# A change to a kernel

A Trainium2 kernel in raw Bass for eight cores. Each change is traced through the code before it is run; then its result is given, and at the end why.

## The inputs

From the reference program:

~~~python
D_MODEL = 1024
BATCH = 1
SEQ = 1024
DEPTH = 1
EPS = 1e-6
CONV_DIM = 512
CONV_WIDTH = 31
NSA_HEADS = 8
NSA_KV_HEADS = 2
HEAD_DIM = 64
NSA_GROUP = NSA_HEADS // NSA_KV_HEADS
NSA_Q_DIM = NSA_HEADS * HEAD_DIM
NSA_KV_DIM = NSA_KV_HEADS * HEAD_DIM
CMP_LEN = 32
CMP_STRIDE = 16
CMP_HIDDEN = 128
SEL_BLOCK = 64
SEL_TOPK = 16
WINDOW = 512
Q_BLOCK = 128
FORCE_SCORE = 1e4
LRU_DIM = 512
LRU_HEADS = 8
LRU_BLOCK = LRU_DIM // LRU_HEADS
LRU_CONV_WIDTH = 4
LRU_C = 8.0
FFN_DIM = ((-(-8 * D_MODEL // 3)) + 255) // 256 * 256
IN_SIZES = [2 * CONV_DIM, NSA_Q_DIM, 6 * NSA_KV_DIM, 3 * NSA_HEADS, LRU_DIM, LRU_DIM]
IN_DIM = sum(IN_SIZES)
IN_SPLITS = [int(v) for v in np.cumsum(IN_SIZES)[:-1]]
N_BRANCH = 3
kernel_name = "hybrid_conv_nsa_rglru_adaln"
~~~

The reference program's inputs, by name, type and shape, before any split over the cores:

~~~text
x: float32 [1, 1024, 1024]
c: float32 [1, 1024]
w_mod: float32 [1, 1024, 6144]
b_mod: float32 [1, 6144]
norm_mix: float32 [1, 1024]
norm_ffn: float32 [1, 1024]
w_in: float32 [1, 1024, 3352]
conv_w_dw: float32 [1, 31, 512]
conv_b_dw: float32 [1, 512]
conv_ln_g: float32 [1, 512]
conv_ln_b: float32 [1, 512]
conv_w_out: float32 [1, 512, 1024]
nsa_pe_k: float32 [1, 32, 64]
nsa_w_ck1: float32 [1, 2048, 128]
nsa_w_ck2: float32 [1, 128, 64]
nsa_pe_v: float32 [1, 32, 64]
nsa_w_cv1: float32 [1, 2048, 128]
nsa_w_cv2: float32 [1, 128, 64]
nsa_w_out: float32 [1, 512, 1024]
lru_w_conv: float32 [1, 4, 512]
lru_b_conv: float32 [1, 512]
lru_w_a: float32 [1, 8, 64, 64]
lru_b_a: float32 [1, 512]
lru_w_x: float32 [1, 8, 64, 64]
lru_b_x: float32 [1, 512]
lru_lam: float32 [1, 512]
lru_w_out: float32 [1, 512, 1024]
w_merge: float32 [1, 1024, 3072]
b_merge: float32 [1, 3072]
w_out: float32 [1, 1024, 1024]
w_ffn_in: float32 [1, 1024, 5632]
w_ffn_out: float32 [1, 2816, 1024]
final_norm: float32 [1024]
~~~

## The kernel

This version passes the check below. Parts that the changes do not touch are left out, as marked.

~~~python
from contextlib import ExitStack
import numpy as np
import concourse.bass as bass
from concourse import mybir
F32 = mybir.dt.float32
F32R = mybir.dt.float32r
ALU = mybir.AluOpType
ACT = mybir.ActivationFunctionType
NCORES = 8
P = 128
S = 1024
D = 1024
KT = D // P
NB = S // P
OWN = S - P
HW = 512
# ... lines 17 to 19 left out
TAPS = 31
HALO = TAPS - 1
NCV = P + HALO
LTAPS = 4
HD = 64
HEADS = 8
GROUP = 4
CMP_LEN, CMP_STRIDE = 32, 16
NL = CMP_LEN // 2
NCMP = (S - CMP_LEN) // CMP_STRIDE + 1
WIN = 512
KW = WIN + P
# ... lines 32 to 38 left out
C_KV = C_Q + HEADS * HD
# ... lines 40 to 44 left out
COL = {}
_n = 0
for _name, _len in (("valid", NB), ("keep", NB), ("b_sc0", KT), ("b_sh0", KT), ("norm_mix", KT), ("b_sc2", KT),
                    ("b_sh2", KT), ("b_g1", KT), ("b_g2", KT), ("norm_ffn", KT), ("conv_b", CC), ("ln_g", CC), ("ln_b", CC), ("lru_b", CC),
                    ("lru_ba", CC), ("lru_bx", CC), ("lam", CC), ("conv_w", CC * TAPS), ("lru_w", CC * LTAPS),
                    ("pe_k", NL), ("pe_v", NL)):
    COL[_name] = (_n, _len)
    _n += _len
# ... lines 53 to 61 stand in the diff
UNITS += [f"wo{h}{k}" for h in range(2) for k in QK]
for _i in range(NF + 2):
    if _i < NF:
        UNITS += [f"fi{_i}{k}" for k in QK]
    if _i >= 2:
        UNITS += [f"fo{_i - 2}{f}" for f in range(2)]
AT = {name: u for u, name in enumerate(UNITS)}
WHOLE = ("w1", "mod", "g", "a", "lg", "q", "out_", "wo")
SPLIT = [u for u, name in enumerate(UNITS) if not name.startswith(WHOLE)]
PE_USED = np.cumsum([not name.startswith("mod") for name in UNITS]).tolist()
# ... lines 72 to 74 left out
    slot, before, count, last = {}, {}, {}, {}
# ... lines 76 to 86 left out
        last[i] = u
    return slot, before, count
RAW_SLOT, RAW_BEFORE, RAW_COUNT = slots(range(len(UNITS)), NRL, NRLX, True)
HI_SLOT, HI_BEFORE, _ = slots(SPLIT, NHI, NHIX, False)
MOD_REST = (("sc2", 4), ("sh2", 3), ("g1", 2), ("g2", 5))
NMP = 3
def build(nc):
    def dram(name, shape, kind="ExternalInput"):
        return nc.dram_tensor(name, shape, F32, kind=kind).ap()
    x_d = dram("x", [S, D])
# ... lines 97 to 108 left out
    with ctx:
# ... lines 110 to 114 left out
        flat = PS[:].rearrange("p b n -> p (b n)")
        HH = at("HH", [P, KT, S], F32R, 0)
        HL = at("HL", [P, KT, S], F32R, 32)
# ... lines 118 to 132 left out
        RA = at("RA", [P, S], F32, 152)
        RI = at("RI", [P, S], F32, 156)
        VST = at("VST", [P, S], F32, 166.5)
        VWT = at("VWT", [P, KW], F32, 170.5)
        V = at("V", [P, NB + KW // P, P], F32, 173)
        ST = at("ST", [P, NL, NCMP], F32, 179.5)
        ST2 = at("ST2", [P, NL, 2 * NCMP + 1], F32, 183.5)
# ... lines 140 to 144 left out
        CVI = at("CVI", [P, CC, NCV], F32, 128)
        CACC = at("CACC", [P, CC, P], F32, 130.5)
        HS = at("HS", [P, CC, P], F32, 201.25)
        OWNW = at("OWNW", [P, KT, NCV], F32, 116)
# ... lines 149 to 153 left out
        KALL = at("KALL", [P, S + KW], F32, 160)
# ... lines 155 to 163 left out
        MP = [at(f"MP{i}", [P, D], F32, kb) for i, kb in enumerate((42.5, 46.5, 145))]
        DIAG = [at("DIAG1", [P, KT, P], F32, 50.5), at("DIAG2", [P, KT, P], F32, 54.5)]
# ... lines 166 to 168 left out
        CSQ = at("CSQ", [P, CC, P], F32, 142)
# ... lines 170 to 185 left out
        CO = 203.25
        IDENT = at("IDENT", [P, P], F32, CO)
# ... lines 188 to 196 left out
        def col(name, i=0, n=1):
            a = COL[name][0] + i
            return COLS[:, a:a + n]
# ... lines 200 to 205 left out
        ROWOK, CB, QSC = sm(72, 1), sm(73, 2), sm(76, 4)
        NM, DEN, RR = [sm(80, 3), sm(83, 3)], [sm(86, 3), sm(89, 3)], [sm(92, 3), sm(95, 3)]
        GSC2, GSH2 = sm(100, 8), sm(108, 8)
        NEGB = sm(116, 8)
        SQ2 = sm(124, 4)
        GCOL = [sm(40, 8), sm(48, 8)]
# ... lines 212 to 226 left out
        mp_loaded = [sem(f"mp_loaded{i}") for i in range(NMP)]
        wax_loaded = [sem(f"wax_loaded{i}") for i in range(2)]
        class Chain:
            def __init__(c, eng, sm_):
                c.eng, c.s, c.n = eng, sm_, 0
            def link(c, ins):
                c.n += 1
                ins.then_inc(c.s, 1)
                c.eng.wait_ge(c.s, c.n)
        def unit_used(name):
            return s["w_mm"], PE_USED[AT[name]]
        def slot_free(eng, name, before):
            u = AT[name]
            if u in before:
                last = UNITS[before[u]]
                if last.startswith("mod"):
                    eng.wait_ge(s["mp_used"], KT * int(last[3]) + int(last[4]) + 1)
                else:
                    eng.wait_ge(*unit_used(last))
            elif u >= AT["fi00"]:
                eng.wait_ge(*unit_used("out_nsa11"))
        def raw(name):
            i = RAW_SLOT[AT[name]]
            return RAWU[:, i, :] if i < NRL else RAWX[:, i - NRL, :]
# ... lines 251 to 256 left out
        def wait_raw(eng, name):
            eng.wait_ge(raw_loaded[RAW_SLOT[AT[name]]], 16 * RAW_COUNT[AT[name]])
        def make_hi(act, name):
            wait_raw(act, name)
            slot_free(act, name, HI_BEFORE)
            act.activation(high_half(name), raw(name), ACT.Copy).then_inc(s["w_hi"], 1)
        def make_low(dve, name):
            u = AT[name]
            dve.wait_ge(s["w_hi"], SPLIT.index(u) + 1)
            dve.tensor_tensor(low_half(name), raw(name), high_half(name).bitcast(F32),
# ... lines 267 to 275 left out
        def positions(half):
            return slice(half * HW, (half + 1) * HW)
        def x_banks(i):
            b = 2 * ((i + 3) % 4)
            return flat[:, HW * b:HW * (b + 2)].rearrange("p (k n) -> p k n", k=KT)
        NST = HEADS
        TILES = [(0, k, P * k) for k in range(NB)] + [(1, k, S + P * k) for k in range(KW // P)] + [(2, 0, S + KW)]
# ... lines 283 to 285 left out
        for u in range(NST):
# ... lines 287 to 292 left out
        OI[NST - 1] = _t
        FILL = [[("gate", "lru", 0)], [("gate", "lru", 1)], [("gate", "conv", 0)], [("gate", "conv", 1)],
                [("gate", "nsa", 0)], [("gate", "nsa", 1)],
                [("out", "lru", 0), ("out", "lru", 1)], [("out", "conv", 0), ("out", "conv", 1)]]
        FILL_AT = {}
        for step in FILL:
            for job in step:
                FILL_AT[job] = len(FILL_AT)
# ... lines 301 to 311 stand in the diff
            sp.dma_start(COLS[:], cols_d).then_inc(s["cols_loaded"], 16)
            x_t = x_d.rearrange("(t p) d -> t p d", p=P)
            def load_x(i):
                if i >= 4:
                    sp.wait_ge(x_loaded[i % 4], 16 * (i // 4))
                sp.dma_start(X[:, i, :], x_t[i]).then_inc(x_loaded[i % 4], 16)
            def load_mod0(n):
                if n >= NWM:
                    sp.wait_ge(s["wm_used"], n - NWM + 1)
                if n >= 4:
                    sp.wait_ge(wm_loaded[n % 4], 16 * (n // 4))
                sp.dma_start(WM[:, n % NWM], mod0_d[n // 2, n % 2]).then_inc(wm_loaded[n % 4], 16)
            def load_unit(name):
                slot_free(sp, name, RAW_BEFORE)
                src = modr_d[int(name[3]), int(name[4])] if name.startswith("mod") else units_d[PE_USED[AT[name]] - 1]
                sp.dma_start(raw(name), src).then_inc(raw_loaded[RAW_SLOT[AT[name]]], 16)
            def load_wax(c):
                if c >= 2:
# ... lines 330 to 338 stand in the diff
            def load_b_merge(n):
                if n:
                    sp.wait_ge(s["fill_used"], FILL_AT["gate", BRANCH[n - 1], 1] + 1)
                else:
                    sp.wait_ge(*unit_used("a3"))
                    sp.wait_ge(s["own_ready"], 1)
                sp.dma_start(BM[:], bmerge_d[n].partition_broadcast(P)).then_inc(s["bm_loaded"], 16)
            sp.dma_start(CROW[0:1, :], c_d.unsqueeze(0)).then_inc(s["c_loaded"], 16)
            for i in range(NB):
                load_x(i)
            load_unit("lx0")
            for k in range(KT):
                if k and k % 2 == 0:
                    load_unit(f"lx{k // 2}")
                load_mod0(2 * k)
                load_mod0(2 * k + 1)
            sp.dma_start(W2[:].rearrange("p a b -> p (a b)"), w2_d).then_inc(s["w2_loaded"], 16)
            load_wax(0)
            load_wax(1)
            for u in range(AT["kc"], AT["q0"]):
                load_unit(UNITS[u])
                if UNITS[u] in ("w1k1", "g1"):
                    load_wax(2 + (UNITS[u] == "g1"))
            sp.wait_ge(s["vt_mm"], 2)
            sp.dma_start(WG[:].rearrange("p k n -> p (k n)"), wgate_d).then_inc(s["wg_loaded"], 16)
            for k in QK:
                load_unit(f"q{k}")
            sp.wait_ge(*unit_used("a3"))
            sp.wait_ge(s["own_ready"], 1)
            load_b_merge(0)
            fill_units = UNITS[AT["gate_lru00"]:AT["out_nsa00"]]
            for name in fill_units[0:8]:
# ... lines 371 to 381 stand in the diff
                    load_b_merge((u + 1) // 2)
            sp.wait_ge(s["att_mx"], NST)
            sp.dma_start(XO[:], x_t[NB - 1]).then_inc(s["xo_loaded"], 16)
            for u in range(AT["wo00"], len(UNITS)):
                load_unit(UNITS[u])
            sp.wait_ge(*unit_used("wo13"))
            sp.dma_start(FNB[:], fnorm_d.partition_broadcast(P)).then_inc(s["fn_loaded"], 16)
            for h in range(2):
                sp.wait_ge(s["fin_row"], h + 1)
                sp.dma_start(out_d[:, h * HW:(h + 1) * HW], OUTR[:, h * HW:(h + 1) * HW]).then_inc(s["out_stored"], 16)
            sp.wait_ge(s["out_stored"], 32)
        @block.gpsimd
        def _(pool):
            step = Chain(pool, s["const_step"])
            step.link(pool.memset(IDENT[:], 0.0))
            pool.affine_select(out=IDENT[:], in_=IDENT[:], compare_op=ALU.not_equal, fill=1.0, base=0,
# ... lines 398 to 402 left out
            for j in range(GROUP):
                for g in range(2):
                    made.link(pool.memset(QSC[g * HD:(g + 1) * HD, j:j + 1], HD ** -0.5 / SLOPES[4 * g + j]))
# ... lines 406 to 408 left out
            for o, n, b in ((BS[:], [[1, S]], -OWN), (BW[:], [[1, KW]], -WIN), (BC[:, 0:NCMP], [[CMP_STRIDE, NCMP]], CMP_LEN - 1 - OWN)):
# ... lines 410 to 415 left out
        def _(act):
            hi = lambda name: make_hi(act, name)
# ... lines 418 to 425 left out
            def turned_x(i):
                act.wait_ge(s["xt_mm"], i + 1)
                act.activation(XT[:, :, i * P:(i + 1) * P], x_banks(i), ACT.Copy).then_inc(s["xt_out_act"], 1)
# ... lines 429 to 451 left out
            for k in range(1, KT):
# ... lines 453 to 455 left out
                modulate(k, slice(0, S), 2)
            hi("kc")
            hi("vc")
# ... lines 459 to 461 left out
            for c in range(CC):
                if c < CC - 1:
                    act.wait_ge(s["lx_mm"], c + 1)
                else:
                    act.wait_ge(*unit_used("lx3"))
                for half in range(2):
                    last = act.activation(LXT[:, c, positions(half)], PS[:, c + 4 * half, :], ACT.Copy)
                last.then_inc(s["lx_out"], 1)
            def put(dst, bank, n, done, out):
                act.wait_ge(*done)
                act.activation(dst, flat[:, HW * bank:HW * bank + n], ACT.Copy).then_inc(s[out], 1)
            def put_window(dst, done, out):
                act.wait_ge(*done)
                act.activation(dst.rearrange("p (h n) -> p h n", h=2), PS[:, 4:6, 0:KW // 2], ACT.Copy).then_inc(s[out], 1)
            def lru_r(c):
                act.wait_ge(s["r_mm"], c + 1)
                if c == 0:
                    act.wait_ge(s["halved"], 1)
                if c:
                    act.wait_ge(s["lru_done"], c)
                act.activation(RA[:], PS[:, 6:8, :], ACT.Tanh, bias=col("lru_ba", c), scale=0.5).then_inc(s["r_out"], 1)
            def lru_i(c):
                act.wait_ge(s["i_mm"], c + 1)
                act.activation(RI[:], PS[:, 6:8, :], ACT.Tanh, bias=col("lru_bx", c), scale=0.5).then_inc(s["i_out"], 1)
                act.wait_ge(s["r_out"], c + 1)
                act.wait_ge(s["sp_ready"], 2)
                act.activation(LXT[:, c, :], RA[:], ACT.Tanh, bias=SP4[:, c:c + 1], scale=SP4[:, c:c + 1]).then_inc(s["lru_tanh"], 1)
                act.activation(RA[:], RA[:], ACT.Exp, bias=NSP4[:, c:c + 1], scale=NSP4[:, c:c + 1]).then_inc(s["lru_exp"], 1)
# ... lines 490 to 495 stand in the diff
                    o = 1 - g
                    act.dma_start(ST2[o * HD:(o + 1) * HD, :, g * NCMP:(g + 1) * NCMP], ST[g * HD:(g + 1) * HD]).then_inc(s["st_crossed"], 16)
            def hidden(a):
                b = 2 * a
                act.wait_ge(*unit_used("w1" + "kv"[a] + "1"))
                act.activation(CB[:, a:a + 1], PS[:, b, 2 * NCMP:2 * NCMP + 1], ACT.Copy).then_inc(s["cb_ready"], 1)
                act.wait_ge(s["cb_ready"], a + 1)
                if a:
                    act.wait_ge(s["cout_mm"], 1)
                act.activation(HID[:], PS[:, b, 0:2 * NCMP].rearrange("p (g n) -> p g n", g=2), ACT.Gelu_apprx_tanh,
                               bias=CB[:, a:a + 1]).then_inc(s["hid_ready"], 1)
            def gate_sigmoid(n):
                act.wait_ge(*unit_used(f"g{2 * n + 1}"))
                if n == 0:
                    act.wait_ge(s["vw_out"], 1)
                a = (0, 5)[n] * HW
                act.activation(SG[:, 2 * n:2 * n + 2, :].rearrange("p c n -> p (c n)"), flat[:, a:a + 2 * NCV], ACT.Tanh, scale=0.5).then_inc(s["g_out"], 1)
            def keep_v(n):
                act.wait_ge(s["vt_mm"], n + 1)
                if n == 0:
                    act.activation(V[:, 0:NB, :], PS[:, 4:6, :], ACT.Copy).then_inc(s["vt_out"], 1)
# ... lines 517 to 548 stand in the diff
            lru_root(3)
            gate_sigmoid(1)
            act.wait_ge(*unit_used("a3"))
            act.wait_ge(s["own_ready"], 1)
            put(LGTOK[:], 0, HW, unit_used("lg3"), "lg_out")
            act.wait_ge(s["lru_done"], CC)
            act.activation(KH[:], KALL[:], ACT.Copy).then_inc(s["att_hi"], 1)
            act.wait_ge(s["lgt_mm"], 1)
            act.activation(LGG[:].rearrange("p a b -> p (a b)"), PS[:, 4, :], ACT.Gelu_apprx_tanh).then_inc(s["lg_gelu"], 1)
            put(QTOK[:], 2, HW, unit_used("q3"), "q_out")
# ... lines 559 to 562 left out
            for j in range(GROUP):
                act.activation(QS[:, j, :], PS[:, 1, j * P:(j + 1) * P], ACT.Copy, scale=QSC[:, j:j + 1]).then_inc(s["qs_ready"], 1)
            act.wait_ge(s["cv_ready"], 2)
            for heads in Q_PARTS:
                act.wait_ge(s["qs_ready"], heads.stop)
                js = slice(heads.start, heads.stop)
                act.activation(QH[:, js], QS[:, js], ACT.Copy).then_inc(s["att_hi"], 1)
            def exps(u):
                j, g = divmod(u, 2)
                b, slope = u % 2, SLOPES[4 * g + j]
                act.wait_ge(s["att_mx"], u + 1)
                for n, (a, e) in enumerate(((0, S), (S, S + KW), (S + KW, S + KW + NCMP))):
                    act.activation(PB[:, b, a:e], PB[:, b, a:e], ACT.Exp, bias=NM[b][:, n:n + 1], scale=slope,
                                   accum_out=DEN[b][:, n:n + 1]).then_inc(s["att_ex"], 1)
            def turned_p(u, k):
# ... lines 578 to 582 left out
                act.activation(PT[:, q % 2, 0:n, :].rearrange("p a b -> p (a b)"),
                               PS[:, 4 + TI[u, k] % 2, 0:n * P], ACT.Copy).then_inc(s["att_ev"], 1)
            def turned_o(u):
                act.wait_ge(s["att_tg"], OI[u] + 1)
                act.activation(YN[:, u // 2, :], PS[:, 4 + OI[u] % 2, 0:P], ACT.Copy).then_inc(s["att_ev"], 1)
# ... lines 588 to 592 left out
            for u in range(NST):
                turned_p(u, 0)
                turned_p(u, 1)
                if u == 5:
                    act.wait_ge(s["small_used"], SMALL_AT["sum",] + 1)
# ... lines 598 to 614 left out
            act.activation(G1B[:], PS[:, 2:4, :], ACT.Copy, scale=0.5).then_inc(s["g1_ready"], 1)
            turned_o(NST - 1)
            act.wait_ge(s["att_pg"], NG * NST)
            act.wait_ge(s["g2_mm"], 1)
            act.activation(G2B[:], PS[:, 0:2, :], ACT.Copy).then_inc(s["g2_ready"], 1)
            for h in range(2):
                act.wait_ge(s["mt_mm"], h + 1)
                act.activation(MT[:, 4 * h:4 * h + 4, :].rearrange("p a b -> p (a b)"), PS[:, 2 + h, :], ACT.Copy).then_inc(s["m_out"], 1)
# ... lines 623 to 631 left out
            for k in range(KT):
                if k % 4 == 0:
                    act.wait_ge(s["x2t_mm"], k // 4 + 1)
                act.activation(HT2[:, k, :], PS[:, 4 + k // 4, (k % 4) * P:(k % 4 + 1) * P], ACT.Identity,
                               bias=GSH2[:, k:k + 1], scale=GSC2[:, k:k + 1]).then_inc(s["h2_plain"], 1)
                if k % 2 == 1:
                    act.wait_ge(s["h2_plain"], k + 1)
                    act.activation(H2H[:, k - 1:k + 1, :], HT2[:, k - 1:k + 1, :], ACT.Copy).then_inc(s["h2_hi"], 1)
            for k in QK:
                hi(f"fi1{k}")
            def silu(i):
                act.wait_ge(*unit_used(f"fi{i}3"))
# ... lines 644 to 646 left out
            def f_high(i):
                act.wait_ge(s["ft_mm"], i + 1)
                if i >= 2:
                    act.wait_ge(*unit_used(f"fo{i - 2}1"))
                act.activation(FH[:, i % 2].rearrange("p a b -> p (a b)"), PS[:, 2 + i % 2, 0:FB], ACT.Copy).then_inc(s["f_hi"], 1)
# ... lines 652 to 668 left out
        def _(pe):
# ... lines 670 to 680 left out
            def lx_products(c, k, half):
                wh, wl = halves(f"lx{k // 2}", 2)
                for n, (w, h) in enumerate(((wh, HH), (wl, HH), (wh, HL))):
                    ins = pe.matmul(PS[:, c + 4 * half, :], w[:, k % 2, c * P:(c + 1) * P], h[:, k, positions(half)],
# ... lines 685 to 694 left out
            for k in range(KT - 1):
                wait_unit(pe, f"lx{k // 2}")
# ... lines 697 to 724 left out
            def lru_gate(a, c):
                if a == 0:
                    pe.wait_ge(wax_loaded[c % 2], 16 * (c // 2 + 1))
                    if c == 0:
                        pe.wait_ge(s["lx_out"], CC)
                    else:
                        pe.wait_ge(s["i_out"], c)
                    pe.wait_ge(s["xr_ready"], c + 1)
                else:
                    pe.wait_ge(s["r_out"], c + 1)
                for half in range(2):
                    last = pe.matmul(PS[:, 6 + half, :], WAX[:, c % 2, a, :], XR[:, c % 2, half * HW:(half + 1) * HW], start=True, stop=True)
                last.then_inc(s["i_mm" if a else "r_mm"], 1)
            def compress_in(a):
                names = [f"w1{'kv'[a]}{i}" for i in range(2)]
                w = [raw(name).rearrange("p (l n) -> p l n", l=NL // 2) for name in names]
                for name in names:
                    wait_raw(pe, name)
                pe.wait_ge(s["st_ready"], 5 * a + 5)
                pe.wait_ge(s["st_crossed"], 32 * a + 32)
                for l in range(NL):
                    last = pe.matmul(PS[:, 2 * a, 0:2 * NCMP + 1], w[l // 8][:, l % 8, :], ST2[:, l, :],
                                     start=(l == 0), stop=(l == NL - 1))
                    if l % 8 == 7:
                        last.then_inc(s["w_mm"], 1)
            def compress_out(a):
                pe.wait_ge(s["hid_ready"], a + 1)
                if a == 0:
                    pe.wait_ge(s["w2_loaded"], 16)
                for g in range(2):
                    if a == 0:
                        last = pe.matmul(PS[g * HD:(g + 1) * HD, 1, P:P + NCMP], W2[:, 0, :], HID[:, g, :], start=True, stop=True)
                    else:
                        last = pe.matmul(PS[0:NCMP, 3, P + g * HD:P + (g + 1) * HD], HID[:, g, :], W2[:, 1, :], start=True, stop=True)
                last.then_inc(s["cout_mm"], 1)
            def conv_pair(kind, n, bank):
                for h in range(2):
                    name = f"{kind}{2 * n + h}"
                    wait_raw(pe, name)
                    w = raw(name).rearrange("p (k n) -> p k n", k=KT)
                    a = HW * bank + NCV * h
                    for k in range(KT):
                        last = pe.matmul(flat[:, a:a + NCV], w[:, k, :], OWNW[:, k, :], start=(k == 0), stop=(k == KT - 1))
                    last.then_inc(s["w_mm"], 1)
            pe.wait_ge(s["lx_out"], 2)
            chan("kc", full(0))
            lru_gate(0, 0)
            chan("vc", full(2))
            lru_gate(1, 0)
            chan("ks", full(4))
            lru_gate(0, 1)
# ... lines 776 to 791 stand in the diff
            last.then_inc(s["vt_mm"], 1)
            pe.wait_ge(s["kvc_ready"], 1)
            conv_pair("a", 0, 1)
            lru_gate(0, 3)
            compress_in(1)
            pe.wait_ge(s["vt_out"], 1)
            for k in range(KW // P):
                last = pe.transpose(PS[:, 4 + k // 4, (k % 4) * P:(k % 4 + 1) * P], VWT[:, k * P:(k + 1) * P], IDENT[:])
            last.then_inc(s["vt_mm"], 1)
            lru_gate(1, 3)
            compress_out(1)
# ... lines 803 to 805 left out
            def rows(out, parts, ha, hb, a=0, e=None):
                terms = []
                for (wh, wl), ks, cols in parts:
                    for i, k in enumerate(ks):
# ... lines 810 to 816 left out
            every = slice(0, HW)
            def by_two(out, name, ha, hb, n):
                wait_unit(pe, f"{name}{n}")
                parts = [(halves(f"{name}{i}", 2), (2 * i, 2 * i + 1), every) for i in QK]
                rows(out, parts, ha, hb, 6 * n, 6 * n + 6).then_inc(s["w_mm"], 1)
            def whole_two(out, name, h, n, nk, first=0):
                wait_raw(pe, f"{name}{n}")
                w = raw(f"{name}{n}").rearrange("p (k n) -> p k n", k=2)
# ... lines 825 to 828 left out
            pe.wait_ge(s["own_ready"], 1)
# ... lines 830 to 850 left out
            def scores(u):
# ... lines 852 to 864 left out
                pe.matmul(PS[:, 3, P:P + NCMP], q, KC[r, 0:NCMP], start=True, stop=True).then_inc(s["att_sc"], 1)
# ... lines 866 to 885 left out
            def turn_o(u):
                pe.wait_ge(s["att_ev"], OI[u] - 1)
                pe.wait_ge(s["att_oo"], u + 1)
                pe.transpose(PS[:, 4 + OI[u] % 2, 0:P], OT[:, (u // 2) % 2, :], IDENT[:]).then_inc(s["att_tg"], 1)
# ... lines 890 to 907 left out
            def small(u):
                pe.wait_ge(s["att_mx"], u + 2)
                for job in SMALL[u]:
# ... lines 911 to 915 left out
                    src = CACC if kind == "sum" else CSQ
# ... lines 917 to 919 left out
            def spread(v, bank, mm):
                pe.wait_ge(s["g_diag"], v + 1)
# ... lines 922 to 960 left out
            pe.wait_ge(s["att_mx"], NST)
# ... lines 962 to 964 left out
            pe.wait_ge(s["att_oo"], NST)
            pe.wait_ge(s["fill_used"], len(FILL_AT))
            pe.wait_ge(s["att_ev"], OI[NST - 1] + 1)
# ... lines 968 to 1027 left out
        def _(dve):
            main = Chain(dve, s["dve_step"])
            link = main.link
            low = lambda name: make_low(dve, name)
            dve.wait_ge(s["cols_loaded"], 16)
            for name in ("b_sc0", "b_sc2"):
                link(dve.tensor_scalar(col(name, 0, KT), col(name, 0, KT), 1.0, None, ALU.add))
            for name in ("lru_ba", "lru_bx", "ln_g", "ln_b"):
                link(dve.tensor_scalar(col(name, 0, CC), col(name, 0, CC), 0.5, None, ALU.mult))
            dve.sem_inc(s["halved"], 1)
            def mean_recip(src, tmp, recip):
                link(dve.tensor_scalar(tmp, src, 1.0 / D, EPS, ALU.mult, ALU.add))
# ... lines 1040 to 1046 left out
            def dot_c(w, out, bias):
                return dve.tensor_tensor_reduce(w, w, CROW[:], 1.0, bias, ALU.mult, ALU.add, out)
            def mod0_dot(n):
# ... lines 1050 to 1052 left out
                    dve.wait_ge(s["c_out"], 1)
                out, bias = (GSC0, "b_sc0") if n % 2 else (GSH0, "b_sh0")
                dot_c(WM[:, n % NWM], out[:, k:k + 1], col(bias, k)).then_inc(s["wm_used"], 1)
            def mod0_finish(k):
                dve.wait_ge(s["wm_used"], 2 * k + 2)
                sc = GSC0[:, k:k + 1]
                dve.tensor_tensor(sc, sc, col("norm_mix", k), ALU.mult).then_inc(s["gsc_ready"], 1)
            def h_low(k, ps, n, inc):
# ... lines 1061 to 1066 stand in the diff
            for i in range(NB):
                root_x(i)
                if i == 0:
                    dve.wait_ge(s["c_mm"], 1)
                    dve.tensor_copy(CROW[:], PS[:, 4:6, :].rearrange("p b n -> p (b n)")).then_inc(s["c_out"], 1)
                if i:
                    scale_x(i - 1)
                if i >= 2 and i % 2 == 0:
# ... lines 1075 to 1079 left out
            low("lx0")
# ... lines 1081 to 1086 left out
            for k in range(1, KT):
                if k < KT - 1:
                    mod0_dot(2 * k + 2)
                h_low(k, slice(0, S), 2 * k + 2, 2)
                if k < KT - 1:
                    mod0_dot(2 * k + 3)
                    mod0_finish(k + 1)
                    if k % 2:
# ... lines 1095 to 1100 stand in the diff
            link(dve.tensor_scalar(NEGB, col("valid", 0, NB), -1.0, -NEG, ALU.add, ALU.mult))
            dve.wait_ge(s["lam_exp"], 1)
            e, z, z2, p = SPT[2], SPT[3], SPT[4], SPT[5]
            link(dve.tensor_scalar(z, e, 2.0, None, ALU.add))
            link(dve.reciprocal(z, z))
            link(dve.tensor_tensor(z, z, e, ALU.mult))
            link(dve.tensor_tensor(z2, z, z, ALU.mult))
            link(dve.tensor_scalar(p, z2, 1.0 / 19, None, ALU.mult))
            for n in range(17, 1, -2):
                link(dve.scalar_tensor_tensor(p, p, 1.0 / n, z2, ALU.add, ALU.mult))
            link(dve.scalar_tensor_tensor(p, p, 1.0, z, ALU.add, ALU.mult))
            link(dve.tensor_scalar(z, SPT[0], 0.0, None, ALU.max))
            link(dve.scalar_tensor_tensor(p, p, 2.0, z, ALU.mult, ALU.add))
# ... lines 1114 to 1117 left out
            def lru_conv(c):
# ... lines 1119 to 1121 left out
                xr_chain.link(dve.tensor_tensor(tail, tail, col("valid", 0, NB).unsqueeze(2).to_broadcast([P, NB, LTAPS - 1]), ALU.mult))
                w = lambda n: col("lru_w", c * LTAPS + n)
                xr_chain.link(dve.tensor_scalar(xr, x0, w(LTAPS - 1), col("lru_b", c), ALU.mult, ALU.add))
                for sh in range(1, LTAPS):
                    ins = dve.scalar_tensor_tensor(xr[:, sh:S], x0[:, 0:S - sh], w(LTAPS - 1 - sh), xr[:, sh:S], ALU.mult, ALU.add)
                    if sh < LTAPS - 1:
                        xr_chain.link(ins)
                    else:
                        ins.then_inc(s["xr_ready"], 1)
                        dve.wait_ge(s["xr_ready"], c + 1)
            lru_chain = Chain(dve, s["lru_step"])
            def lru_scan(c, between=None):
                lk = lru_chain.link
                x0, xr = LXT[:, c, :], XR[:, c % 2, :]
                dve.wait_ge(s["i_out"], c + 1)
                lk(dve.scalar_tensor_tensor(RI[:], RI[:], 1.0, xr, ALU.add, ALU.mult))
                dve.wait_ge(s["lru_exp"], c + 1)
                lk(dve.tensor_tensor(xr, RA[:], RA[:], ALU.mult))
                dve.scalar_tensor_tensor(x0, xr, 1.0, x0, ALU.add, ALU.mult).then_inc(s["lru_v"], 1)
                first = RA[:].rearrange("p (b t) -> p b t", t=P)[:, :, 0]
                lk(dve.tensor_tensor(first, first, col("keep", 0, NB), ALU.mult))
                if between:
                    between()
                dve.wait_ge(s["lru_sqrt"], c + 1)
                lk(dve.tensor_tensor(RI[:], RI[:], x0, ALU.mult))
                lk(dve.tensor_tensor_scan(xr, RA[:], RI[:], 0.0, ALU.mult, ALU.add))
                dve.tensor_copy(HS[:, c, :], xr[:, OWN:S]).then_inc(s["lru_done"], 1)
            def stage(a):
                if a:
# ... lines 1151 to 1163 stand in the diff
                dve.wait_ge(s["g_out"], n + 1)
                a = (1, 4)[n] * HW
                src = flat[:, a:a + 2 * NCV].rearrange("p (c n) -> p c n", c=2)
                dst = CVI[:, 2 * n:2 * n + 2, :]
                dve.scalar_tensor_tensor(dst, SG[:, 2 * n:2 * n + 2, :], 1.0, src, ALU.add, ALU.mult).then_inc(s["cv_ready"], 1)
                dve.wait_ge(s["cv_ready"], n + 1)
                dve.tensor_scalar(dst[:, :, HALO:], dst[:, :, HALO:], 0.5, None, ALU.mult).then_inc(s["cv_masked"], 1)
                dve.tensor_scalar(dst[:, :, 0:HALO], dst[:, :, 0:HALO], col("valid", NB - 2), 0.5, ALU.mult, ALU.mult).then_inc(s["cv_masked"], 1)
                dve.wait_ge(s["cv_masked"], 2 * n + 2)
            def taps(pair, a, e):
                for t in range(a, e):
                    for i in range(2):
                        n, c = 2 * (pair * TAPS + t) + i, 2 * pair + i
                        src, w = CVI[:, c, t:t + P], col("conv_w", c * TAPS + t)
                        if t == 0:
                            ins = dve.tensor_scalar(CACC[:, c, :], src, w, col("conv_b", c), ALU.mult, ALU.add)
                        else:
# ... lines 1181 to 1216 stand in the diff
            bc = BC[:, 0:8 * (NB - 1)].rearrange("p (b t) -> p b t", t=8)
            dve.tensor_tensor(bs, bs, NEGB.unsqueeze(2).to_broadcast([P, NB, P]), ALU.add)
            dve.tensor_tensor(bw, bw, NEGB[:, NB - KW // P:].unsqueeze(2).to_broadcast([P, KW // P, P]), ALU.add)
# ... lines 1220 to 1239 stand in the diff
                dve.wait_ge(s["att_hi"], part + 2)
                js = slice(Q_PARTS[part].start, Q_PARTS[part].stop)
                dve.tensor_tensor(QL[:, js], QS[:, js], QH[:, js].bitcast(F32), ALU.subtract).then_inc(s["att_lo"], 1)
            taps(0, 22, 24)
            q_low(0)
            taps(0, 24, TAPS)
            att = Chain(dve, s["att_step"])
            dve.wait_ge(s["gate_out"], 1)
            att.link(dve.tensor_scalar(GT[:], GT[:], 0.5, 0.5, ALU.mult, ALU.add))
            def maxima(u):
                j, g = divmod(u, 2)
# ... lines 1251 to 1254 left out
                for n, (o, ps, bias) in enumerate((
                        (PB[:, b, 0:S], flat[:, 0:S], BS[:]),
                        (PB[:, b, S:S + KW], flat[:, S:S + KW], BW[:]),
                        (PB[:, b, S + KW:S + KW + NCMP], PS[:, 3, P:P + NCMP], BC[:, 0:NCMP]))):
                    dve.tensor_tensor_reduce(o, ps, bias, 1.0, -3e38, ALU.add, ALU.max, NM[b][:, n:n + 1]).then_inc(s["att_mxd"], 1)
                dve.wait_ge(s["att_mxd"], 3 * u + 3)
                dve.tensor_scalar(NM[b], NM[b], -SLOPES[4 * g + j], None, ALU.mult).then_inc(s["att_mx"], 1)
            def weights(u):
                j, g = divmod(u, 2)
# ... lines 1264 to 1268 left out
            def outputs(u):
                j, g = divmod(u, 2)
# ... lines 1271 to 1277 left out
                dve.scalar_tensor_tensor(o, PS[:, 6, 2 * HD:3 * HD], r[:, 2:3], o, ALU.mult, ALU.add).then_inc(s["att_oo"], 1)
# ... lines 1279 to 1291 left out
            def used(job):
                kind = job[0]
                if kind == "gate":
                    dve.wait_ge(*unit_used(f"gate_{job[1]}{job[2]}3"))
                else:
                    dve.wait_ge(*unit_used(f"out_{job[1]}{job[2]}1"))
                if kind == "gate":
# ... lines 1299 to 1301 left out
                    dve.tensor_tensor(GM[:, n, cs], PS[:, 7, :], BM[:, cs], ALU.add).then_inc(s["fill_used"], 1)
# ... lines 1303 to 1319 left out
            for u in range(NST):
# ... lines 1321 to 1326 left out
                if u == 7:
                    dve.wait_ge(s["ln_tanh"], 1)
                    dve.scalar_tensor_tensor(CACC[:], CSQ[:], 1.0, CACC[:], ALU.add, ALU.mult).then_inc(s["ln_silu"], 1)
                if u < 4:
                    taps(1, TAPS_FIRST + u * TAPS_STEP, TAPS_FIRST + (u + 1) * TAPS_STEP)
                if u == 6:
                    dve.wait_ge(s["ln_rstd"], 1)
                    link(dve.tensor_tensor(CACC[:], CACC[:], RS[:].unsqueeze(1).to_broadcast([P, CC, P]), ALU.mult))
                    for c in range(CC):
                        dve.tensor_scalar(CACC[:, c, :], CACC[:, c, :], col("ln_g", c), col("ln_b", c), ALU.mult, ALU.add).then_inc(s["ln_norm"], 1)
# ... lines 1337 to 1348 left out
            for h in range(2):
                dve.wait_ge(*unit_used(f"out_nsa{h}1"))
# ... lines 1351 to 1355 left out
            for h in range(2):
                cs = slice(h * HW, (h + 1) * HW)
                dve.wait_ge(*unit_used(f"wo{h}3"))
                link(dve.tensor_tensor(X1[:, cs], PS[:, 4 + h, :], G1B[:, cs], ALU.mult))
                dve.tensor_tensor(X1[:, cs], X1[:, cs], XO[:, cs], ALU.add).then_inc(s["x1_ready"], 1)
# ... lines 1361 to 1367 left out
            for n in QK:
                ks = slice(2 * n, 2 * n + 2)
                dve.wait_ge(s["h2_hi"], n + 1)
                dve.tensor_tensor(H2L[:, ks, :], HT2[:, ks, :], H2H[:, ks, :].bitcast(F32), ALU.subtract).then_inc(s["h2_lo"], 1)
# ... lines 1372 to 1393 left out
            for h in range(2):
                cs = slice(h * HW, (h + 1) * HW)
                dve.wait_ge(*unit_used(f"fo{NF - 1}{h}"))
                link(dve.tensor_tensor(OUTR[:, cs], PS[:, 6 + h, :], G2B[:, cs], ALU.mult))
                dve.tensor_tensor(X1[:, cs], X1[:, cs], OUTR[:, cs], ALU.add).then_inc(s["fin_ready"], 1)
# ... lines 1399 to 1469 left out
    for core in range(NCORES):
# ... lines 1471 to 1487 left out
~~~

## The check

Each version is built for the chip and then run in the instruction-level simulator with its race detector on. The run must end, and the outputs must be finite and agree with the reference within bounds. A version can fail by a data race, a semaphore race, a deadlock, NaN or inf, wrong values, a read of memory that it has not written, or a refusal by the build. The simulator fills memory that was never written with NaN and refuses most reads of bytes that still belong to an earlier tile.

## Change 1, to the kernel above

~~~diff
--- before.py
+++ after.py
@@ -53,9 +53,12 @@
 NCOL = _n
 UW = 1024
 QK = range(4)
-UNITS = [f"lx{k}" for k in QK] + ["kc", "vc", "mod00", "mod01", "ks", "mod02", "mod03", "vs", "mod04", "mod05"]
-UNITS += ["w1k0", "w1k1", "kw", "vw", "mod06", "mod07", "g0", "g1", "a0", "a1"]
-UNITS += ["w1v0", "w1v1", "g2", "g3", "a2", "a3"]
+NRV = 3
+def mods(a, e):
+    return [f"mod{n // KT}{n % KT}" for n in range(a, e)]
+UNITS = [f"lx{k}" for k in QK] + ["kc", "vc"] + mods(0, 2) + ["ks", "vs"] + mods(2, 6) + ["kw"] + mods(6, 10)
+UNITS += ["w1k0", "w1k1", "vw"] + mods(10, 14) + ["g0", "g1", "a0", "a1"] + mods(14, 17) + ["w1v0", "w1v1"] + mods(17, 20)
+UNITS += ["g2", "g3", "a2", "a3"] + mods(20, 24)
 UNITS += [f"lg{k}" for k in QK] + [f"q{k}" for k in QK]
 UNITS += [f"gate_{b}{h}{k}" for b in BRANCH for h in range(2) for k in QK]
 UNITS += [f"out_{b}{h}{k}" for b in BRANCH for h in range(2) for k in range(2)]
@@ -301,11 +304,18 @@
         SMALL = {4: [("sum",)], 5: [("var",)]}
         SMALL_AT = {job: n for n, u in enumerate(SMALL) for job in SMALL[u]}
         SMALL_COL = {job: 3 * HW + P * (2 + i) for u in SMALL for i, job in enumerate(SMALL[u])}
-        MOD_ROWS = [2, 3, 3, 3, 5, 5, 2, 1]
-        ROWS_LATE = [1, 1, 1, 1, 2, 2, 1, 1]
-        MOD_STEP = [[divmod(KT + sum(MOD_ROWS[:u]) + i, KT) for i in range(n)] for u, n in enumerate(MOD_ROWS)]
+        MOD_ROWS = [1] * NST
+        ROWS_LATE = [0, 0, 0, 1, 1, 1, 1, 1]
+        MOD_STEP = [[divmod(NRV * KT + sum(MOD_ROWS[:u]) + i, KT) for i in range(n)] for u, n in enumerate(MOD_ROWS)]
         TAPS_FIRST = 7
         TAPS_STEP = (TAPS - TAPS_FIRST) // 4
+        def stage_head(copy, a, g):
+            r = slice(g * HD, (g + 1) * HD)
+            src = flat[r, 2 * HW * a:2 * HW * a + S].rearrange("p (c l o) -> p o l c", o=2, l=NL // 2)
+            for o, dst in ((g, ST2[r, :, g * NCMP:(g + 1) * NCMP]), (1 - g, ST[r])):
+                for h in range(2):
+                    ins = copy(dst[:, h * NL // 2:(h + 1) * NL // 2, :], src[:, o, :, h:h + NCMP])
+                ins.then_inc(s["st_ready"], 1)
         block = ctx.enter_context(nc.Block())
         @block.sync
         def _(sp):
@@ -330,9 +340,9 @@
                     sp.wait_ge(s["i_mm"], c - 1)
                 sp.dma_start(WAX[:, c % 2].rearrange("p a b -> p (a b)"), wax_d[c]).then_inc(wax_loaded[c % 2], 16)
             def load_mod_row(v, r):
-                n = KT * (v - 1) + r
+                n = KT * (v - NRV) + r
                 if n >= NMP:
-                    sp.wait_ge(s["mp_used"], KT + n - NMP + 1)
+                    sp.wait_ge(s["mp_used"], NRV * KT + n - NMP + 1)
                 else:
                     sp.wait_ge(s["lru_done"], CC)
                 sp.dma_start(MP[n % NMP][:], modr_d[v, r]).then_inc(mp_loaded[n % NMP], 16)
@@ -371,11 +381,10 @@
                 load_unit(name)
             for u in range(NST):
                 names = fill_units[4 * (u + 2):4 * (u + 3)] or [f"out_nsa{h}{k}" for h in range(2) for k in range(2)][:4 * (7 - u)]
-                for n, (v, k) in enumerate(MOD_STEP[u]):
+                for name in names[0:2]:
+                    load_unit(name)
+                for v, k in MOD_STEP[u]:
                     load_mod_row(v, k)
-                    if n == 1:
-                        for name in names[0:2]:
-                            load_unit(name)
                 for name in names[2:]:
                     load_unit(name)
                 if u in (1, 3):
@@ -490,6 +499,9 @@
             def lru_root(c):
                 act.wait_ge(s["lru_v"], c + 1)
                 act.activation(LXT[:, c, :], LXT[:, c, :], ACT.Sqrt, scale=0.25).then_inc(s["lru_sqrt"], 1)
+            def stage(a):
+                act.wait_ge(*unit_used("w1k1" if a else "kc"))
+                stage_head(lambda dst, src: act.activation(dst, src, ACT.Copy), a, 1)
             def cross(a):
                 act.wait_ge(s["st_ready"], 5 * a + 5)
                 for g in range(2):
@@ -517,32 +529,34 @@
                 else:
                     act.activation(V[:, NB:, :].rearrange("p k n -> p (k n)"), flat[:, 4 * HW:4 * HW + KW], ACT.Copy).then_inc(s["vt_out"], 1)
             hi("ks")
+            hi("vs")
+            stage(0)
             lru_r(0)
-            hi("vs")
             cross(0)
+            hi("kw")
             lru_i(0)
+            lru_root(0)
             put(KALL[:, 0:S], 4, S, unit_used("ks"), "ks_out")
-            lru_root(0)
-            hi("kw")
-            hi("vw")
             lru_r(1)
             put(VST[:], 4, S, unit_used("vs"), "vs_out")
             lru_i(1)
+            hi("vw")
+            lru_root(1)
+            put_window(KALL[:, S:], unit_used("kw"), "kw_out")
+            lru_r(2)
             hidden(0)
-            put_window(KALL[:, S:], unit_used("kw"), "kw_out")
+            stage(1)
+            put_window(VWT[:], unit_used("vw"), "vw_out")
+            cross(1)
+            lru_i(2)
             act.wait_ge(s["cout_mm"], 1)
             act.activation(KC[:, 0:NCMP], PS[:, 1, P:P + NCMP], ACT.Copy).then_inc(s["kvc_ready"], 1)
-            lru_root(1)
-            lru_r(2)
-            cross(1)
-            put_window(VWT[:], unit_used("vw"), "vw_out")
-            lru_i(2)
+            lru_root(2)
             keep_v(0)
             gate_sigmoid(0)
-            lru_root(2)
             lru_r(3)
+            keep_v(1)
             hidden(1)
-            keep_v(1)
             lru_i(3)
             act.wait_ge(s["cout_mm"], 2)
             act.activation(VC[0:NCMP, :], PS[0:NCMP, 3, P:2 * P], ACT.Copy).then_inc(s["kvc_ready"], 1)
@@ -776,16 +790,16 @@
             pe.wait_ge(s["ks_out"], 1)
             chan("vs", full(4))
             lru_gate(1, 1)
-            compress_in(0)
             pe.wait_ge(s["vs_out"], 1)
             chan("kw", windowed(4))
             lru_gate(0, 2)
-            compress_out(0)
+            compress_in(0)
             pe.wait_ge(s["kw_out"], 1)
             chan("vw", windowed(4))
+            compress_out(0)
+            lru_gate(1, 2)
             pe.wait_ge(s["own_ready"], 1)
             conv_pair("g", 0, 0)
-            lru_gate(1, 2)
             pe.wait_ge(s["vw_out"], 1)
             for k in range(NB):
                 last = pe.transpose(PS[:, 4 + k // 4, (k % 4) * P:(k % 4 + 1) * P], VST[:, k * P:(k + 1) * P], IDENT[:])
@@ -1061,6 +1075,26 @@
                 dve.wait_ge(s["h_hi"], n)
                 dve.wait_ge(s["h_plain"], n)
                 dve.tensor_tensor(HL[:, k, ps], HPL[:, k, ps], HH[:, k, ps].bitcast(F32), ALU.subtract).then_inc(s["h_lo"], inc)
+            def mod_row(v, k):
+                n = KT * v + k
+                if v < NRV:
+                    w = raw(f"mod{v}{k}")
+                    wait_raw(dve, f"mod{v}{k}")
+                else:
+                    i = n - NRV * KT
+                    w = MP[i % NMP][:]
+                    dve.wait_ge(mp_loaded[i % NMP], 16 * (i // NMP + 1))
+                out, bias = ((GSC2, "b_sc2"), (GSH2, "b_sh2"), (GCOL[0], "b_g1"), (GCOL[1], "b_g2"))[v]
+                dot_c(w, out[:, k:k + 1], col(bias, k)).then_inc(s["mp_used"], 1)
+                if v == NRV and k == KT - 1:
+                    spread_diagonal(1)
+            def spread_diagonal(n):
+                dve.wait_ge(s["mp_used"], KT * (n + 3))
+                dve.tensor_tensor(DIAG[n][:], IDENT[:].unsqueeze(1).to_broadcast([P, KT, P]),
+                                  GCOL[n].unsqueeze(2).to_broadcast([P, KT, P]), ALU.mult).then_inc(s["g_diag"], 1)
+            def mod_rows(first, last):
+                for n in range(first, last):
+                    mod_row(*divmod(n, KT))
             def root_x(i):
                 dve.wait_ge(s["x_sq"], i + 1)
                 mean_recip(SSQ[:, i:i + 1], RTMP[:, i:i + 1], "x_recip")
@@ -1095,6 +1129,7 @@
                         low(f"lx{(k + 1) // 2}")
             low("kc")
             low("vc")
+            mod_rows(0, 2)
             lam = col("lam", 0, CC)
             link(dve.tensor_scalar(SPT[0], lam, -1.0, None, ALU.mult))
             dve.tensor_tensor(SPT[1], lam, SPT[0], ALU.max).then_inc(s["lam_abs"], 1)
@@ -1151,13 +1186,7 @@
                     dve.wait_ge(*unit_used("w1k1"))
                 else:
                     dve.wait_ge(*unit_used("kc"))
-                for g in range(2):
-                    r = slice(g * HD, (g + 1) * HD)
-                    src = flat[r, 2 * HW * a:2 * HW * a + S].rearrange("p (c l o) -> p o l c", o=2, l=NL // 2)
-                    for o, dst in ((g, ST2[r, :, g * NCMP:(g + 1) * NCMP]), (1 - g, ST[r])):
-                        for h in range(2):
-                            ins = dve.tensor_copy(dst[:, h * NL // 2:(h + 1) * NL // 2, :], src[:, o, :, h:h + NCMP])
-                        ins.then_inc(s["st_ready"], 1)
+                stage_head(dve.tensor_copy, a, 0)
                 dve.tensor_copy(ST2[:, :, 2 * NCMP], col("pe_" + "kv"[a], 0, NL)).then_inc(s["st_ready"], 1)
             def conv_values(n):
                 dve.wait_ge(*unit_used(f"a{2 * n + 1}"))
@@ -1181,36 +1210,17 @@
                             dve.wait_ge(s["conv_step"], n - 1)
                             ins = dve.scalar_tensor_tensor(CACC[:, c, :], src, w, CACC[:, c, :], ALU.mult, ALU.add)
                         ins.then_inc(s["conv_step"], 1)
-            def mod_row(v, k):
-                n = KT * v + k
-                if v == 0:
-                    w = raw(f"mod{v}{k}")
-                    wait_raw(dve, f"mod{v}{k}")
-                else:
-                    i = n - KT
-                    w = MP[i % NMP][:]
-                    dve.wait_ge(mp_loaded[i % NMP], 16 * (i // NMP + 1))
-                out, bias = ((GSC2, "b_sc2"), (GSH2, "b_sh2"), (GCOL[0], "b_g1"), (GCOL[1], "b_g2"))[v]
-                dot_c(w, out[:, k:k + 1], col(bias, k)).then_inc(s["mp_used"], 1)
-                if v >= 2 and k == KT - 1:
-                    spread_diagonal(v - 2)
-            def spread_diagonal(n):
-                dve.wait_ge(s["mp_used"], KT * (n + 3))
-                dve.tensor_tensor(DIAG[n][:], IDENT[:].unsqueeze(1).to_broadcast([P, KT, P]),
-                                  GCOL[n].unsqueeze(2).to_broadcast([P, KT, P]), ALU.mult).then_inc(s["g_diag"], 1)
-            def mod_rows(v, first, last):
-                for k in range(first, last):
-                    mod_row(v, k)
             def ffn_scale():
                 dve.wait_ge(s["mp_used"], KT)
                 link(dve.tensor_tensor(GSC2, GSC2, col("norm_ffn", 0, KT), ALU.mult))
-            dve.tensor_tensor(OWNW[:], HH[:, :, OWN - HALO:S].bitcast(F32), HL[:, :, OWN - HALO:S].bitcast(F32), ALU.add).then_inc(s["own_ready"], 1)
             lru_conv(0)
             low("ks")
             lru_conv(1)
             low("vs")
             stage(0)
-            mod_rows(0, 0, 4)
+            mod_rows(2, 6)
+            dve.tensor_tensor(OWNW[:], HH[:, :, OWN - HALO:S].bitcast(F32), HL[:, :, OWN - HALO:S].bitcast(F32), ALU.add).then_inc(s["own_ready"], 1)
+            low("kw")
             dve.wait_ge(s["table_made"], 1)
             bs = BS[:].rearrange("p (b t) -> p b t", t=P)
             bw = BW[:].rearrange("p (b t) -> p b t", t=P)
@@ -1220,20 +1230,24 @@
             link(dve.tensor_tensor(bc, bc, NEGB[:, 0:NB - 1].unsqueeze(2).to_broadcast([P, NB - 1, 8]), ALU.add))
             dve.wait_ge(s["const_set"], 11)
             link(dve.tensor_tensor(ROWOK, ROWOK, col("valid", NB - 2), ALU.max))
-            def window_lows():
-                low("kw")
-                low("vw")
-            lru_scan(0, window_lows)
+            lru_scan(0)
             lru_conv(2)
-            mod_rows(0, 4, 8)
-            lru_scan(1, lambda: stage(1))
+            mod_rows(6, 10)
+            low("vw")
+            lru_scan(1, lambda: mod_rows(10, 12))
             lru_conv(3)
             ffn_scale()
-            lru_scan(2, lambda: conv_values(0))
+            stage(1)
+            mod_rows(12, 14)
+            lru_scan(2, lambda: mod_rows(14, 17))
+            conv_values(0)
+            lru_scan(3, lambda: mod_rows(17, 20))
             taps(0, 0, 8)
-            lru_scan(3, lambda: taps(0, 8, 14))
             conv_values(1)
-            taps(0, 14, 22)
+            mod_rows(20, 24)
+            taps(0, 8, 22)
+            dve.wait_ge(*unit_used("vw"))
+            spread_diagonal(0)
             dve.wait_ge(s["att_hi"], 1)
             dve.tensor_tensor(KL[:], KALL[:], KH[:].bitcast(F32), ALU.subtract).then_inc(s["att_lo"], 1)
             def q_low(part):
~~~

### Trace

1. The hunks in order.
 - H1: UNITS reordered; NRV=3; 24 `mod` rows now pass through raw slots, where eight did.
 - H2: MOD_ROWS one per step, ROWS_LATE, MOD_STEP from row 24; new `stage_head` (ST, ST2, `st_ready`).
 - H3, H4: `load_mod_row` indices; two units now load before the row at each attention step but the last.
 - H5, H6: ACT gets `stage(a)` for partitions 64-127; the ACT sequence around `hi`, `lru_*`, `hidden`, `cross` is reordered.
 - H7: PE order becomes vs, kw, gate(0,2), `compress_in(0)`, vw, `compress_out(0)`, gate(1,2), then g0 and g1.
 - H8, H9: `mod_row` and `spread_diagonal` move up; `mod_rows(0, 2)` is early.
 - H10-H12: DVE stages g=0 only; OWNW moves later; mod rows are spread through the scans; `spread_diagonal(0)` comes before attention.

2. Unit order against PE order. `unit_used` compares `w_mm` with PE_USED, so non-mod UNITS must follow PE issue. UNITS gives lx, kc, vc, ks, vs, kw, w1k0, w1k1, vw, g0, g1, a0, a1, w1v0, w1v1, g2, g3, a2, a3. PE runs kc, vc, ks, vs, kw, `compress_in(0)`, vw, `conv_pair("g", 0, 0)`, `conv_pair("a", 0, 1)`, `compress_in(1)`. They agree as far as printed. The host packing of `units_d` is left out.

3. Order on `w_hi`. SPLIT has kc, vc, ks, vs, kw, vw. ACT issues `hi` in that order, and DVE runs `low` in that order. Each low waits for `SPLIT.index(u) + 1`. Closed.

4. Count on `st_ready`. DVE stage gives 2 (two dst, one increment each) plus 1 for the pe column; ACT gives 2. The total is 5 per stage, as `5 * a + 5` expects. Could stage(1) increments meet the wait for 5? Both engines' stage(1) wait for `unit_used("w1k1")`, and PE's `compress_in(0)` itself waited for 5 and for `st_crossed` 32. Closed. The same wait covers reuse of ST (its crossing DMAs landed) and ST2 (its matmuls ended).

5. PSUM under the split staging. ACT reads partitions 64-127 of banks 0-1 while DVE reads 0-63. The Trainium skill's PSUM page says that different quadrants of one bank may be accessed at once, so this is no collision. Bank 0 is next written by `compress_in(0)`, after all five increments. Banks 2-3 behave likewise: `compress_in(1)` waits for 10. PSUM to SBUF Copy is legal on ACT. Only the second half-copy increments, but the PSUM page calls the ACT queue strict FIFO, and the increment sits on the last engine instruction.

6. Does ACT write ST and ST2 over bytes that DVE still reads? ACT waits for kc. The kc matmuls use every HL slice, hence follow every `h_low`; the last `mod0_dot` was issued before the last `h_low`. Closed on the printed DVE order.

7. First trips for deadlock. ACT: hi ks, hi vs, stage(0), lru_r(0). PE: kc, gate(0,0) (needs xr_ready 1, and DVE runs `lru_conv(0)` first), vc, gate(1,0) (r_out 1), ks, gate(0,1). DVE: conv 0, low ks, conv 1, low vs, stage(0), rows 2-5, OWNW, low kw. Low kw needs ACT's `hi("kw")`, which follows `cross(0)`; that needs only stage(0) on both engines. Then `lru_root(0)` now comes before the ks copy and waits for `lru_v` 1, from `lru_scan(0)`, which needs i_out 1 and lru_exp 1. ACT has issued both. No cycle.

8. Middle trip. DVE `low("vw")` needs hi vw, after lru_i(1), which needs i_mm 2: PE gate(1,1) after vs, after ks_out. All are earlier. `lru_root(1)` waits for lru_v 2, issued before the `mod_rows(10, 12)` callback. `lru_r(2)` needs lru_done 2. PE gate(0,2) needs wax 2, which SP loads after w1k1, waiting for i_mm 1. `hidden(0)` follows `compress_in(0)`; vw follows kw_out; `compress_out(0)` follows hid_ready 1; `lru_i(2)` follows gate(1,2). Closed.

9. Last trips. `cross(1)` needs st_ready 10; DVE stage(1) follows lru_scan(1) and lru_conv(3), with no need of lru_i(2). `lru_scan(2)` emits lru_v before its callback for rows 14-16. PE g0 and g1 need own_ready, long set; a0 and a1 wait for kvc_ready 1, which ACT now gives after lru_i(2). `lru_r(3)` needs lru_done 3; keep_v(1) needs only `compress_in(1)` and vt_out 1; lru_i(3) follows. `conv_values(0)` needs a1 and g_out 1, both issued without lru_scan(3). Closed.

10. Raw slots. NRL and the allocator are left out, so take eight rotating slots as an example. With lx0 as unit 0, w1k1 is 20 and waits for row 4 (12); row 10 (22) waits for kw (14); row 14 (30) waits for row 10; row 17 (35) waits for g1 (27); row 20 (42) waits for w1v1 (34). Each occupant's consumer precedes the new unit's consumer. Rows leave DVE in order 0..23, and `slot_free` waits for `KT * v + k + 1` on mp_used. Closed for that example.

11. MP indices. For v=3, n runs 0..7. Load n>=3 waits for 24+n-2; DVE row n-3 brings mp_used to exactly that. The DVE wait is `16 * (i // NMP + 1)`, the right load of slot i % 3. The end row calls `spread_diagonal(1)`, which waits for 32. `g_diag` increments remain in order 0, 1.

12. Does `names[0:2]` before the row block the row? At u=0 SP waits to reload slots before row 24. ROWS_LATE is 0 for u=0..2, so the row's place in the DVE step matters, and the DVE loop and PE fill lines are left out. If the loaded slot needs PE fill of step u, and that fill needs DVE work behind the row, there would be a cycle; nothing printed shows it. Left open.

13. `spread_diagonal(0)` now writes DIAG[0] at 50.5-54.5 KiB, inside HL (32-64 KiB). HL readers: PE through vw, for which `dve.wait_ge(*unit_used("vw"))` stands directly before it, and OWNW, on DVE itself before rows 6-23, whose mp_used increments `spread_diagonal(0)` waits for. Is `pe` reading HL after vw? g and a use OWNW; the lg, q and gate operands are left out, but SP already overwrites MP at 42.5 after a3 and `own_ready`. The bytes could also hold another early tile whose declaration is left out; nothing printed names one.

14. GCOL rows 16-23 are written before mp_used 24, which the spread awaits. GCOL[0] `sm(40, 8)` is now written earlier, its first four columns during the scans and the rest after them; the printed sm ranges from 72 up and GCOL[1] `sm(48, 8)` do not meet it, and the others below are left out. GSC2 and GSH2 `sm(100)`, `sm(108)` do not meet NEGB at 116. `ffn_scale` waits for KT=8, met after row 7; rows up to 11 are issued by then.

15. OWNW later: its readers (conv_pair, SP, ACT) all wait for `own_ready`, and HH and HL are intact then, since MP and DIAG writes come after. `conv_values(0)` later holds bank 1 longer; the printed ACT wait for cv_ready 2 precedes the QH copies, but the PE wait before bank 1 is rewritten is left out.

16. Weighing. No printed line fails. Steps 4, 5 and 7-9 close on their waits. What stays open is step 12 (possible hang), step 13 (possible race on DIAG[0]) and step 15. The riskiest new access is DIAG[0] over HL, closed by the wait on `unit_used("vw")`. The forecast is a pass.

Verdict before the run: it passes the check (chance of passing: 71 in 100).

### Result

The version passed the check. It also gave the right result on a Trainium2 chip.

## Why change 1 passed

A near version failed with a data race:

~~~text
RaceCondition: Single-core race (core 0)
READ(LOU_52) without proper synchronization with prior op WRITE(RAWU_51) that updates raw_loaded6 to 48, but this READ only waited on raw_loaded6 >= 32. The prior op is SDMA packets on HWDGE queue of SP (qSPDynamicHW) engines 0,1,2,3,4,5,6,7,8,9,10,11,12,13,14,15 (#54 on engine 0).
Prior Instruction I-230 :  SP DMACopy wait:S[w_mm]>=10 out=[dt.float32@RAWU_51_set+6144:[[9216, 128], [1, 1024]]] in=[dt.float32@mod_rest_set+1572864:[[1024, 128], [1, 1024]]] queue=qSPDynamicHW mode=Copy oob_is_err=True cce_op=AluOpType.bypass single_packet=False ant_dge_precooked=True  update:S[raw_loaded6]+=16
[cut]
~~~

From that version to this one:

~~~diff
--- before.py
+++ after.py
@@ -57,6 +57,6 @@
 def mods(a, e):
     return [f"mod{n // KT}{n % KT}" for n in range(a, e)]
-UNITS = [f"lx{k}" for k in QK] + ["kc", "vc"] + mods(0, 2) + ["ks", "vs"] + mods(2, 6) + ["kw", "vw"] + mods(6, 10)
-UNITS += ["w1k0", "w1k1"] + mods(10, 14) + ["g0", "g1", "a0", "a1"] + mods(14, 17) + ["w1v0", "w1v1"] + mods(17, 20)
+UNITS = [f"lx{k}" for k in QK] + ["kc", "vc"] + mods(0, 2) + ["ks", "vs"] + mods(2, 6) + ["kw"] + mods(6, 10)
+UNITS += ["w1k0", "w1k1", "vw"] + mods(10, 14) + ["g0", "g1", "a0", "a1"] + mods(14, 17) + ["w1v0", "w1v1"] + mods(17, 20)
 UNITS += ["g2", "g3", "a2", "a3"] + mods(20, 24)
 UNITS += [f"lg{k}" for k in QK] + [f"q{k}" for k in QK]
@@ -536,5 +536,4 @@
             hi("kw")
             lru_i(0)
-            hi("vw")
             lru_root(0)
             put(KALL[:, 0:S], 4, S, unit_used("ks"), "ks_out")
@@ -542,4 +541,5 @@
             put(VST[:], 4, S, unit_used("vs"), "vs_out")
             lru_i(1)
+            hi("vw")
             lru_root(1)
             put_window(KALL[:, S:], unit_used("kw"), "kw_out")
@@ -1231,7 +1231,8 @@
             dve.wait_ge(s["const_set"], 11)
             link(dve.tensor_tensor(ROWOK, ROWOK, col("valid", NB - 2), ALU.max))
-            lru_scan(0, lambda: low("vw"))
+            lru_scan(0)
             lru_conv(2)
             mod_rows(6, 10)
+            low("vw")
             lru_scan(1, lambda: mod_rows(10, 12))
             lru_conv(3)
~~~

`unit_used` turns a unit's place in UNITS into a count on `w_mm`: `return s["w_mm"], PE_USED[AT[name]]`. The code's own rule is therefore that the non-`mod` names in UNITS must stand in the order in which PE uses them.

Here UNITS has `["w1k0", "w1k1", "vw"]`, and PE runs `chan("kw", windowed(4))`, `compress_in(0)`, `chan("vw", windowed(4))`. The counts are kw 9, w1k0 10, w1k1 11, vw 12.

The near version put vw before w1k0, which makes vw 10, while the diff leaves PE's order alone. `w_mm` then reaches 10 when `compress_in(0)` has done its first eight `l`, with vw's products still ahead.

The message fits. The DMA waits for `w_mm>=10`, and its source offset 1572864 is row 12, mod14. Offset 6144 is raw slot 6, and the row pitch 9216 makes nine slots of 1024. In the near list mod00, vw and mod14 are units 6, 15 and 24, nine apart, so mod14 overwrites vw's slot. The read waited only for vw's load (`raw_loaded6 >= 32`). It is likely PE's read of vw's low half; the message does not name that instruction, and the low halves' placement is left out.

The trace in hindsight. Step 2 decided it: it matched UNITS with PE's issue order and found "They agree as far as printed", which is exactly what the near version lacked. Step 15 slips in calling SP and ACT readers of OWNW: on the printed lines only `conv_pair` reads it, and SP and ACT merely wait for `own_ready` before later work. Step 10 rested on a guess, "eight rotating slots as an example"; the near message's pitch shows nine, so in a nine-slot rotation row 14 (unit 30) follows vw (21), whose count is 12. The trace did not single out that reuse and ranked DIAG[0] as riskiest. Steps 12, 13 and 15 left doubts resting on left-out lines; the pass shows no hang on the fill loads, no reported race on DIAG[0] and none on bank 1 in this build.

To carry over. When a change reorders units whose slots are freed by one running count, recount each unit's position in the list against the order in which PE increments that count.
